# A change to a kernel

A Trainium2 kernel in raw Bass for eight cores. Each change is traced through the code before it is run; then its result is given, and at the end why.

## The inputs

From the reference program:

~~~python
D_MODEL = 1024
BATCH = 32
SEQ = 256
DEPTH = 4
DEC_BATCH = 2
DEC_SEQ = 2048
PAST_LEN = 256
GRID_W = 64
N_HEADS = 8
HEAD_DIM = 64
ATTN_WIDTH = N_HEADS * HEAD_DIM
CONV_WIDTH = D_MODEL // 2
CONV_K = 3
D_FF = 4 * D_MODEL
WIN_R = 8
WIN_C = 16
Q_BLOCK = 128
IN_COLS = 3 * ATTN_WIDTH + 3 * CONV_WIDTH + 2 * D_MODEL
SPLIT_POINTS = (ATTN_WIDTH, 2 * ATTN_WIDTH, 3 * ATTN_WIDTH,
                3 * ATTN_WIDTH + CONV_WIDTH, 3 * ATTN_WIDTH + 2 * CONV_WIDTH,
                3 * ATTN_WIDTH + 3 * CONV_WIDTH, 3 * ATTN_WIDTH + 3 * CONV_WIDTH + D_MODEL)
SCALE = HEAD_DIM ** -0.5
ALPHA = (2.0 * DEPTH) ** 0.25
BETA = (8.0 * DEPTH) ** -0.25
LN_EPS = 1e-5
def setup_inputs(seed: int = 0) -> dict:
    key = jax.random.key(seed)
    ks = jax.random.split(key, 32)
    n = jax.random.normal
    f32 = jnp.float32
    d = D_MODEL
    return {
        'x_prompt': n(ks[0], (BATCH, SEQ, d), f32),
        'x_sample': n(ks[1], (DEC_BATCH, DEC_SEQ, d), f32),
        'cache_k': n(ks[2], (DEC_BATCH, DEPTH, N_HEADS, PAST_LEN, HEAD_DIM), f32),
        'cache_v': n(ks[3], (DEC_BATCH, DEPTH, N_HEADS, PAST_LEN, HEAD_DIM), f32),
        'c': n(ks[4], (DEC_BATCH, d), f32),
        'c_ctx': n(ks[5], (d,), f32),
        'w_mod': n(ks[6], (DEPTH, d, 6 * d), f32) * (0.5 * d ** -0.5),
        'b_mod': n(ks[7], (DEPTH, 6 * d), f32) * 0.01,
        'w_in': n(ks[8], (DEPTH, d, IN_COLS), f32) * d ** -0.5,
        'rpb': n(ks[9], (DEPTH, N_HEADS, 2 * WIN_R - 1, 2 * WIN_C - 1), f32) * 0.5,
        'conv_w': n(ks[10], (DEPTH, CONV_K, CONV_WIDTH), f32) * CONV_K ** -0.5,
        'conv_b': n(ks[11], (DEPTH, CONV_WIDTH), f32) * 0.01,
        'w_attn_proj': n(ks[12], (DEPTH, ATTN_WIDTH, d), f32) * ATTN_WIDTH ** -0.5,
        'w_conv_proj': n(ks[13], (DEPTH, CONV_WIDTH, d), f32) * CONV_WIDTH ** -0.5,
        'w_o': n(ks[14], (DEPTH, d, d), f32) * (BETA * d ** -0.5),
        'ln1_g': 1.0 + 0.01 * n(ks[15], (DEPTH, d), f32),
        'ln1_b': 0.01 * n(ks[16], (DEPTH, d), f32),
        'w1': n(ks[17], (DEPTH, d, D_FF), f32) * d ** -0.5,
        'b1': 0.01 * n(ks[18], (DEPTH, D_FF), f32),
        'w2': n(ks[19], (DEPTH, D_FF, d), f32) * (BETA * D_FF ** -0.5),
        'b2': 0.01 * n(ks[20], (DEPTH, d), f32),
        'ln2_g': 1.0 + 0.01 * n(ks[21], (DEPTH, d), f32),
        'ln2_b': 0.01 * n(ks[22], (DEPTH, d), f32),
    }
~~~

## The kernel

This version passes the check below. Parts that the changes do not touch are left out, as marked.

~~~python
import numpy as np
from contextlib import ExitStack
import concourse.bass as bass
import concourse.mybir as mybir
from concourse.bass_utils import run_bass_kernel_spmd
F32 = mybir.dt.float32
BF16 = mybir.dt.bfloat16
AF = mybir.ActivationFunctionType
ALU = mybir.AluOpType
D = 1024
DEPTH = 4
H = 8
HD = 64
# ... lines 14 to 24 left out
TS = (256, 768, 1280, 0, 1792)
TN = (512, 512, 512, 256, 192)
# ... lines 27 to 34 left out
QBLK = 14
UNITS = ("A0", "A1", "A2", "A3", "A4", "A5", "U0", "U1", "U2", "U3", "G0", "G1", "G2", "G3", "G4", "G5", "G6", "B0", "B1", "M0", "M1", "M2")
UNITS_OF = {"k": ("A0", "A1"), "v": ("A4", "A2"), "q": ("A3", "A5"), "u": ("A0", "A1"), "cg": ("A4", "A2"),
            "ga0": ("A0", "A1"), "bg": ("A4", "A2"), "ap0": ("A3",), "ga1": ("B0", "B1"), "ap1": ("A5",),
            "gc0": ("A0", "A1"), "cp0": ("A3",), "gc1": ("A4", "A2"), "cp1": ("A5",), "wo": ("U0", "U1", "U2", "U3")}
W1_UNITS = (("A0", "A1", "A4", "A2"), ("U2", "U3", "G0", "G1"))
MOD_UNITS = ("G6", "M0", "M1", "M2")
# ... lines 42 to 47 stand in the diff
CO = {}
_at = 0
for _n, _w in (("bmod", 192), ("l1g", 32), ("l1b", 32), ("l2g", 32), ("l2b", 32), ("b1", 128), ("b2", 32), ("cw", 48),
               ("cb", 16), ("ctxb", 1), ("cond", 16), ("flag", 8)):
    CO[_n] = _at
    _at += _w
NCONST = _at
class Counts:
# ... lines 56 to 58 left out
    def sig(self, sem, *names, by=1):
        self.reached[sem] = self.reached.get(sem, 0) + by
        for n in names:
            self.events[n] = (sem, self.reached[sem])
        return self.sems[sem], by
    def at(self, *name):
        if self.table is None:
            return self.sems["pe_out"], 1
        sem, value = self.table[name]
        return self.sems[sem], value
class Ring:
# ... lines 70 to 76 left out
    def before(self, *name):
        k = self.place[name] - self.n
        return self.order[k] if k >= 0 else None
class Places:
    def __init__(self):
        self.last, self.had, self.where = {}, {}, {}
        self.turn = 0
    def take(self, places, *name):
        self.where[name] = tuple(places)
        self.had[name] = [self.last[p] for p in places if p in self.last]
        for p in places:
            self.last[p] = name
# ... lines 89 to 97 left out
def tile_steps(l, t):
    if t == 3:
        return [([("k", 0, 0, 256, 0), ("k", 1, 0, 256, 256)], [], 512)]
    n = TN[t]
    if t == 4:
        both = [([("x", 0, 0, n, 0), ("x", 1, 0, n, n)], [], 2 * n)]
        groups = ((0, 1, 2), (3, 4))
    else:
        both = [([("x", c, 0, n, 0)], [], n) for c in range(2)]
# ... lines 107 to 112 left out
    steps = []
    for g in groups:
# ... lines 115 to 129 left out
        steps.append((pieces, masks, off))
    return both + steps
def beats(l):
    steps = []
    for hp in range(4):
        for t in full_tiles(l):
            ts = tile_steps(l, t)
            for n, (pieces, masks, cols) in enumerate(ts):
                steps.append((hp, t, pieces, masks, cols, n == 0, n == len(ts) - 1))
    groups = [(kind, cc, t) for kind in ("u", "cg") for t, _ in z_tiles(l) for cc in range(4)]
    mods = list(range(4, 12)) if l == 0 else []
    units = []
    for n, w in enumerate(groups):
        if n < 4 * len(mods) and n % 4 == 3:
            units += [("mod", 0, mods[n // 4], 0), ("mod", 0, mods[n // 4], 1)]
        units += [w + (0,), w + (1,)]
    share = [3 if b >= 2 and steps[b - 2][5] else 1 for b in range(len(steps))]
    total, upto, between = sum(share), 0, []
    for b in range(len(steps)):
# ... lines 149 to 156 left out
def plan():
    bank, unit = Places(), Places()
    R = {"p": Ring(NPB), "pt": Ring(NPT), "sc": Ring(NSC)}
# ... lines 160 to 172 left out
    def kv(l, t, n, norm):
# ... lines 174 to 185 left out
    for l in range(DEPTH):
        tiles = full_tiles(l)
        last = tiles[-1]
        kvt = kv_tiles(l)
# ... lines 190 to 193 left out
        for n, (t, nk) in enumerate(kvt):
            kv(l, t, nk, full_tiles(l - 1)[-1] if n == 0 and l else None)
        for hp in range(4):
# ... lines 197 to 200 left out
        steps, between = beats(l)
# ... lines 202 to 225 left out
        for half in range(2):
# ... lines 227 to 236 left out
        for half in range(2):
# ... lines 238 to 283 left out
        if l + 1 == DEPTH:
            sums(l, 2, last)
            scratch(l, 2, last)
    return bank, unit, R
def emit(table):
    nc = bass.Bass("TRN2", target_bir_lowering=False)
    def din(name, shape, dt=F32):
        return nc.dram_tensor(name, list(shape), dt, kind="ExternalInput").ap()
    def dout(name, shape):
        return nc.dram_tensor(name, list(shape), F32, kind="ExternalOutput").ap()
    x_d = [din(f"x{t}", [128, 8 * TN[t]]) for t in range(5)]
# ... lines 295 to 306 left out
    y_o = [dout(f"y{t}", [128, 8 * TN[t]]) for t in range(4)]
    kT_o = dout("kT_out", [DEPTH, 512, NOUT])
    v_o = dout("v_out", [DEPTH, NOUT, 512])
    xs_d = [nc.dram_tensor(f"xs{t}", [128, 8 * TN[t]], F32).ap() for t in range(4)]
# ... lines 311 to 315 left out
    GK = sb("GK", [128, 14336], BF16)
# ... lines 317 to 331 left out
    XB = X[:, :].bitcast(BF16)
    SC = [SCR[:, 512 * i:512 * (i + 1)] for i in range(NSC)]
    MS = [X[:, 896 * i:896 * (i + 1)] for i in range(2)]
    EM = [XB[:, at_:at_ + 7168].rearrange("p (h f) -> p h f", h=2) for at_ in (3584, 24576)]
    V = XB[:, 10752:10752 + 13056].rearrange("p (c h f) -> p c h f", c=17, h=4)
    KT = GK[:, 0:8704].rearrange("p (h t) -> p h t", h=4)
# ... lines 338 to 352 left out
    sig, at = C.sig, C.at
    bank, unit, R = plan()
    def ps(*name):
        b = bank.where[name][0]
        return PS[b // 2][:, (b % 2) * 512:(b % 2) * 512 + 512]
# ... lines 358 to 361 left out
    pt = lambda *n: PT[R["pt"].slot(*n)]
    sc = lambda *n: SC[R["sc"].slot(*n)]
    xt = lambda t: X[:, XOFF[t]:XOFF[t] + 8 * TN[t]].rearrange("p (c n) -> p c n", c=8)
    cst = lambda n, i: CST[:, CO[n] + i:CO[n] + i + 1]
    cond = lambda t: 1 if t == 3 else 0
    der = lambda kind, t, c: DER[:, kind, cond(t), c:c + 1]
    tok = lambda t, n=None: slice(TS[t], TS[t] + (n or TN[t]))
    g1v = lambda t, c: GE[:, c, :] if t == 4 else GA[:, c, tok(t)]
    WIN_COLS = {"q": 0, "k": 512, "v": 1024, "u": 1536, "bg": 2048, "cg": 2560, "ga0": 3072, "ga1": 3584, "gc0": 4096, "gc1": 4608}
    def vslot(chunk):
        return (chunk - 2) % 17
# ... lines 373 to 375 left out
        if t == 3:
            return Z[:, cc, shift:shift + 256]
        b = 258 * (1 + 2 * t)
        return Z[:, cc, b:b + 516].rearrange("p (s w) -> p s w", w=258)[:, :, shift:shift + 256]
    def like_z(ap, t):
        return ap.rearrange("p (s w) -> p s w", w=256) if t < 3 else ap
    def tensor_program(e):
# ... lines 383 to 388 stand in the diff
            nk = 4 * len(halves)
            for kc in range(nk) if part is None else range(4 * part, 4 * part + 4):
                w = wunit(*halves[kc // 4])[:, kc % 4, :]
                if chunks:
                    e.wait_ge(*at(*chunks, kc))
                mm = e.matmul(ps(*name)[:, 0:n], lhsT=lhs(w, kc), rhs=rhs(w, kc), start=(kc == 0), stop=(kc == nk - 1))
            return mm
# ... lines 396 to 398 left out
        def mod_half_group(l, g, half):
            if half == 0:
                for kh in range(2):
                    e.wait_ge(*at("w", "mod", l, g, kh))
                claim("mod", l, g)
            for fl in (2 * half, 2 * half + 1):
                for kc in range(8):
                    mm = e.matmul(ps("mod", l, g)[:, 2 * fl:2 * fl + 2],
                                  lhsT=wunit("mod", l, g, kc // 4)[:, kc % 4, fl * 128:(fl + 1) * 128], rhs=SCB[:, kc, :],
                                  start=(kc == 0), stop=(kc == 7))
            if half:
                mm.then_inc(*sig("pe_out", ("w_read", "mod", l, g, 0), ("w_read", "mod", l, g, 1), ("psg", "mod", l, g)))
        def kv(l, t, n, last, norm):
# ... lines 412 to 417 left out
            for i in range(4):
                mm = group(("k", l, t, i), n, wk, lambda w, kc: w[:, i * 128:(i + 1) * 128], lambda w, kc: HM[:, kc, tok(t, n)],
                           chunks=("h", l, t) if t < 4 and i == 0 else None)
                mm.then_inc(*sig("pe_out", ("psg", "k", l, t, i), *([("w_read",) + w for w in wk] if last and i == 3 else [])))
# ... lines 422 to 425 left out
            for i in range(n // 128):
                mm = group(("v", l, t, i), 512, wv, lambda w, kc: HM[:, kc, TS[t] + i * 128:TS[t] + (i + 1) * 128], lambda w, kc: w)
                mm.then_inc(*sig("pe_out", ("psg", "v", l, t, i),
                                 *([("w_read",) + w for w in wv] if last and i == n // 128 - 1 else [])))
        def q_group(l, hp, t, last):
# ... lines 431 to 433 left out
            mm = group(("q", l, hp, t), TN[t], wq, lambda w, kc: w[:, hp * 128:(hp + 1) * 128], lambda w, kc: HM[:, kc, tok(t)])
            mm.then_inc(*sig("pe_out", ("psg", "q", l, hp, t), *([("w_read",) + w for w in wq] if last else [])))
        def z_group(kind, l, cc, t, n, half, first, last):
            wz = [(kind, l, 0), (kind, l, 1)]
            if first:
                loaded(*wz)
            mm = group((kind, l, cc, t), n, wz, lambda w, kc: w[:, cc * 128:(cc + 1) * 128], lambda w, kc: HM[:, kc, tok(t, n)],
                       half)
            if half:
                mm.then_inc(*sig("pe_out", ("psg", kind, l, cc, t), *([("w_read",) + w for w in wz] if last else [])))
        def attention(l):
            steps, between = beats(l)
            tiles = full_tiles(l)
            zt = z_tiles(l)
            e.wait_ge(*at("kctx", l))
# ... lines 449 to 460 stand in the diff
                    claim("s", l, b)
                    if first:
                        e.wait_ge(*at("q", l, hp, t))
                    pair = PS[b % 2]
                    for src, idx, q0, q1, off in pieces:
                        for h in range(2):
                            lo, hi = 64 * h, 64 * h + 64
                            if src == "k":
                                lhs = KT[lo:hi, hp, idx * 128:(idx + 1) * 128]
                            else:
                                lhs = KCX[lo:hi, hp, idx * 128:(idx + 1) * 128]
# ... lines 472 to 478 stand in the diff
                    prob = PB[R["p"].slot(l, b - 2)]
                    if first:
                        claim("acc", l, hp, t, 0)
                        claim("acc", l, hp, t, 1)
                    for n, (src, idx, q0, q1, off) in enumerate(pieces):
                        begin, end = first and n == 0, last and n == len(pieces) - 1
                        for part in range(2):
                            for h in range(2):
                                if part:
                                    lhs = ONES[:, 0:64]
                                elif src == "k":
                                    lhs = V[:, vslot(idx), hp, 128 * h:128 * h + 64]
                                else:
                                    lhs = VCX4[:, idx, hp, 128 * h:128 * h + 64]
                                mm = e.matmul(ps("acc", l, hp, t, part)[64 * h:64 * h + 64, q0:q1], lhsT=lhs,
                                              rhs=prob[:, h, off:off + q1 - q0], start=begin, stop=end)
                        if end:
# ... lines 496 to 503 stand in the diff
                for half in range(2):
                    wg = [(f"{gn}{half}", l, 0), (f"{gn}{half}", l, 1)]
                    wp = [(f"{pn}{half}", l, 0)]
                    wb = [("bg", l, 0), ("bg", l, 1)]
                    for t in tiles:
                        n = TN[t]
                        end = t == tiles[-1]
                        for ol in range(4):
                            oc = half * 4 + ol
                            if t == 0 and ol == 0:
                                loaded(*wg)
                            mm = group((gn, l, t, oc), n, wg, lambda w, kc: w[:, ol * 128:(ol + 1) * 128],
                                       lambda w, kc: HM[:, kc, tok(t)])
                            mm.then_inc(*sig("pe_out", ("psg", gn, l, t, oc),
                                             *([("w_read",) + w for w in wg] if end and ol == 3 else [])))
                            if rnd == 0 and half == 1:
                                if t == 0 and ol == 0:
                                    loaded(*wb)
                                mm = group(("bg", l, t, ol), n, wb, lambda w, kc: w[:, ol * 128:(ol + 1) * 128],
                                           lambda w, kc: HM[:, kc, tok(t)])
                                mm.then_inc(*sig("pe_out", ("psg", "bg", l, t, ol),
                                                 *([("w_read",) + w for w in wb] if end and ol == 3 else [])))
                            if t == 0 and ol == 0:
                                loaded(*wp)
                            if half == 0 and ol == 0:
                                e.wait_ge(*(at("attn", l, 3, t) if rnd == 0 else at("bgz", l, t, 3)))
                            mm = group((pn, l, t, oc), n, wp, lambda w, kc: w[:, ol * 128:(ol + 1) * 128],
                                       lambda w, kc: QA[:, kc, tok(t)] if rnd == 0 else zview(kc, t, 1))
                            mm.then_inc(*sig("pe_out", ("psg", pn, l, t, oc), *([("proj", l, rnd)] if end and oc == 7 else []),
                                             *([("w_read",) + w for w in wp] if end and ol == 3 else [])))
        def wo(l, t, last, norm):
# ... lines 535 to 538 left out
            for oc in range(8):
                if norm is not None and oc == 4:
                    ln_sums(l, 1, norm)
                mm = group(("wo", l, t, oc), TN[t], ww[oc // 4], lambda w, kc: w[:, (oc % 4) * 128:(oc % 4) * 128 + 128],
                           lambda w, kc: g1v(t, kc))
                mm.then_inc(*sig("pe_out", ("psg", "wo", l, t, oc), *([("wo", l, t)] if oc == 7 else []),
                                 *([("w_read",) + w for w in ww[0] + ww[1]] if last and oc == 7 else [])))
        def ln_sums(l, which, t):
            n = TN[t]
            claim("sum", l, which, t)
            claim("sq", l, which, t)
            for c in range(8):
                e.wait_ge(*at("ys", l, which, t, c))
                ys = YS2[:, c, 0:n] if which == 2 else g1v(t, c)
                e.matmul(ps("sum", l, which, t)[:, 0:n], lhsT=ONES[:, :], rhs=HM[:, c, tok(t)], start=(c == 0), stop=(c == 7))
                mm = e.matmul(ps("sq", l, which, t)[:, 0:n], lhsT=ONES[:, :], rhs=ys, start=(c == 0), stop=(c == 7))
            mm.then_inc(*sig("pe_out", ("psg", "sum", l, which, t), ("psg", "sq", l, which, t)))
        def w1(l, g, t, last, norm=None):
# ... lines 557 to 559 left out
            for fc in range(8):
                if norm is not None and fc == 4:
                    ln_sums(l, 1, norm)
                mm = group(("w1", l, g, t, fc), TN[t], ww[fc // 4], lambda w, kc: w[:, (fc % 4) * 128:(fc % 4) * 128 + 128],
                           lambda w, kc: HM[:, kc, tok(t)], chunks=("h2", l, t) if g == 0 and fc == 0 else None)
                mm.then_inc(*sig("pe_out", ("psg", "w1", l, g, t, fc),
                                 *([("w_read",) + w for w in ww[0] + ww[1]] if last and fc == 7 else [])))
        def w2(l, g, t, k, last, norm):
# ... lines 568 to 571 left out
            for oc in range(8):
                if norm is not None and oc == 4:
                    ln_sums(l, 2, norm)
                mm = group(("w2", l, g, t, oc), TN[t], ww[oc // 4], lambda w, kc: w[:, (oc % 4) * 128:(oc % 4) * 128 + 128],
                           lambda w, kc: HID[k % 2][:, kc, 0:TN[t]])
                mm.then_inc(*sig("pe_out", ("psg", "w2", l, g, t, oc), *([("ff_read", l, k)] if oc == 7 else []),
                                 *([("w_read",) + w for w in ww[0] + ww[1]] if last and oc == 7 else [])))
        def mod_half(l, k):
            m = mod_halves(l, k)
            if m:
                mod_half_group(l + 1, *m)
        e.wait_ge(*at("cond"))
        e.wait_ge(*at("ones"))
        for g in range(4):
            mod_half_group(0, g, 0)
            mod_half_group(0, g, 1)
        for l in range(DEPTH):
            tiles = full_tiles(l)
            kvt = kv_tiles(l)
            for n, (t, nk) in enumerate(kvt):
                kv(l, t, nk, n == len(kvt) - 1, full_tiles(l - 1)[-1] if n == 0 and l else None)
# ... lines 593 to 597 left out
            for n, t in enumerate(tiles):
# ... lines 599 to 601 left out
            for k, (g, t) in enumerate(items):
# ... lines 603 to 608 left out
    def scalar_program(e):
        def staged(name, n):
            freed = R["sc"].before(*name)
            if freed:
                if freed[0] in "kv":
                    e.wait_ge(*at("stg_out", *freed))
                else:
                    e.wait_ge(*at("sc_read", *freed))
            e.activation(out=sc(*name)[:, 0:n], in_=ps(*name)[:, 0:n], func=AF.Identity).then_inc(
                *sig("act_out", ("stg",) + name))
# ... lines 619 to 632 stand in the diff
                e.wait_ge(*(at("spill", l - 1, x) if l else at("h", 0, x)))
            e.activation(out=V[:, vslot(TS[t] // 128 + i), :, :].rearrange("p h (s f) -> p h s f", s=3)[:, :, 0:3:2, :],
                         in_=ps(*name).rearrange("p (h s f) -> p h s f", h=4, s=2), func=AF.Identity).then_inc(
                *sig("act_out", ("psg_read",) + name, *([("v_in", l)] if last else [])))
        def load_em(l, hp, n):
            h, qt = n // 4, n % 4
            k = (l, hp * 2 + h, qt)
            e.wait_ge(*at("ms", *k))
            if n == 0 and hp <= 1:
                for x in ((0, 1), (3,))[hp]:
                    e.wait_ge(*(at("spill", l - 1, x) if l else at("h", 0, x)))
                if hp == 1 and l <= 1:
                    e.wait_ge(*at("h", l, 4))
            if n == 0 and hp >= 2:
                e.wait_ge(*at("em_read", l, hp - 2))
            e.activation(out=EM[hp % 2][:, h, qt * QBLK * 64:(qt + 1) * QBLK * 64], in_=MS[n % 2], func=AF.Exp).then_inc(
                *sig("act_out", ("ms_read",) + k, ("em", l, hp)))
        def attention(l):
            steps, between = beats(l)
# ... lines 652 to 661 stand in the diff
                    hp, t = steps[b - 3][0], steps[b - 3][1]
                    n = TN[t]
                    freed = R["sc"].before("rden", l, hp, t)
                    if freed[0] in "kv":
                        e.wait_ge(*at("stg_out", *freed))
                    else:
                        e.wait_ge(*at("sc_read", *freed))
                    rd = sc("rden", l, hp, t)
                    e.wait_ge(*at("psg", "acc", l, hp, t))
                    e.activation(out=rd[:, 0:n], in_=ps("acc", l, hp, t, 1)[:, 0:n], func=AF.Ln).then_inc(
                        *sig("act_out", ("den_ln", l, hp, t), ("psg_read", "acc", l, hp, t, 1)))
                    e.wait_ge(*at("den_ln", l, hp, t))
                    e.activation(out=rd[:, 0:n], in_=rd[:, 0:n], func=AF.Exp, scale=-1.0).then_inc(
                        *sig("act_out", ("rden", l, hp, t)))
                if b < nb:
                    hp, t, pieces, masks, cols, first, last = steps[b]
                    freed = R["p"].before(l, b)
                    if freed:
                        e.wait_ge(*at("p_read", *freed))
                    e.wait_ge(*at("psg", "s", l, b))
                    pair = PS[b % 2][:, :].rearrange("p (e n) -> p e n", e=2)[:, :, 0:cols]
                    prob = PB[R["p"].slot(l, b)][:, :, 0:cols]
                    if pieces[0][0] == "x":
                        e.activation(out=prob, in_=pair, func=AF.Exp, bias=cst("ctxb", 0), scale=SCALE).then_inc(
                            *sig("act_out", ("e", l, b), ("p", l, b), ("psg_read", "s", l, b)))
                    elif not masks:
                        e.activation(out=prob, in_=pair, func=AF.Exp, scale=SCALE).then_inc(
                            *sig("act_out", ("e", l, b), ("p", l, b), ("psg_read", "s", l, b)))
# ... lines 690 to 696 stand in the diff
        def gates(l):
            tiles = full_tiles(l)
            for rnd, gn in enumerate(("ga", "gc")):
                for half in range(2):
                    for t in tiles:
                        for ol in range(4):
                            oc = half * 4 + ol
                            freed = R["pt"].before(gn, l, t, oc)
                            if freed:
                                e.wait_ge(*at("pt_read", *freed))
                            e.wait_ge(*at("psg", gn, l, t, oc))
                            e.activation(out=pt(gn, l, t, oc)[:, 0:TN[t]], in_=ps(gn, l, t, oc)[:, 0:TN[t]],
                                         func=AF.Sigmoid).then_inc(
                                *sig("act_out", (gn, l, t, oc), ("psg_read", gn, l, t, oc)))
        def ybys(l, which, t, c):
            n = TN[t]
# ... lines 713 to 715 left out
            if which == 2 and c == 0 and t != 0:
                ts = full_tiles(l)
                e.wait_ge(*at("psg", "sq", l, 2, ts[ts.index(t) - 1]))
            ys = YS2[:, c, 0:n] if which == 2 else g1v(t, c)
            e.activation(out=HM[:, c, tok(t)], in_=xt(t)[:, c, :], func=AF.Identity).then_inc(*sig("act_out"))
            e.activation(out=ys, in_=xt(t)[:, c, :], func=AF.Square).then_inc(*sig("act_out", ("ys", l, which, t, c)))
        def rstd(l, which, t):
            n = TN[t]
            buf = sc("rstd", l, which, t)
            e.wait_ge(*at("var", l, which, t))
            e.activation(out=buf[:, 0:n], in_=buf[:, 0:n], func=AF.Ln, bias=EPSC[:, 0:1], scale=1.0).then_inc(
                *sig("act_out", ("var_ln", l, which, t)))
            e.wait_ge(*at("var_ln", l, which, t))
            e.activation(out=buf[:, 0:n], in_=buf[:, 0:n], func=AF.Exp, scale=-0.5).then_inc(
                *sig("act_out", ("rstd", l, which, t)))
        def modulated(l, which, t, c):
# ... lines 732 to 735 left out
            e.activation(out=HM[:, c, tok(t)], in_=xt(t)[:, c, :], func=AF.Identity, bias=der(k + 1, t, c),
                         scale=der(k, t, c)).then_inc(*sig("act_out", names + (c,), names))
        def square(l, k, fc):
# ... lines 739 to 742 left out
            e.activation(out=HID[k % 2][:, fc, 0:TN[t]], in_=pt("w1", l, g, t, fc)[:, 0:TN[t]], func=AF.Square).then_inc(
                *sig("act_out", ("ff", l, g, t, fc), ("pt_read", "w1", l, g, t, fc)))
        def mlp(l):
            tiles = full_tiles(l)
            nt = len(tiles)
            for n, t in enumerate(tiles):
# ... lines 749 to 762 left out
            for k, (g, t) in enumerate(items):
                n = tiles.index(t)
                end = k + 1 == len(items)
                if not end and k >= 1:
# ... lines 767 to 770 left out
                if g == 3:
                    for c in range(8):
                        ybys(l, 2, t, c)
                        if n >= 2 and end:
# ... lines 775 to 777 left out
        def ln_tail(l):
            tiles = full_tiles(l)
            kvt = kv_tiles(l + 1) if l + 1 < DEPTH else ()
            for n in range(max(2, len(kvt))):
                if n == 1:
                    rstd(l, 2, tiles[-1])
                for c in range(10):
                    if c < 8 and n < len(kvt):
                        kv_evict(l + 1, n, c)
                    if c >= 2 and n < 2:
                        modulated(l, 2, tiles[len(tiles) - 2 + n], c - 2)
                if n < min(4, len(kvt)):
                    load_em(l + 1, 0, 2 * n)
                    load_em(l + 1, 0, 2 * n + 1)
        def kv_evict(l, n, c):
            kvt = kv_tiles(l)
            t, nk = kvt[n]
            end = n == len(kvt) - 1
            if c < 4:
                k_evict(l, t, c, nk, end and c == 3)
            elif c - 4 < nk // 128:
                v_evict(l, t, c - 4, end and c - 4 == nk // 128 - 1)
        e.wait_ge(*at("const"))
        e.activation(out=SCB[:, :, :], in_=CST[:, CO["cond"]:CO["cond"] + 16].rearrange("p (k n) -> p k n", k=8),
                     func=AF.Silu).then_inc(*sig("act_out", ("cond",)))
        for n in range(len(kv_tiles(0))):
            for c in range(8):
                kv_evict(0, n, c)
            if n < 4:
                load_em(0, 0, 2 * n)
                load_em(0, 0, 2 * n + 1)
        for l in range(DEPTH):
            attention(l)
# ... lines 811 to 813 left out
    def vector_program(e):
        def mod_in(l, g):
            e.wait_ge(*at("psg", "mod", l, g))
            b0 = CO["bmod"] + l * 48 + g * 4
            e.tensor_tensor(out=MODV[:, l % 2, g * 4:g * 4 + 4, :], in0=ps("mod", l, g)[:, 0:8].rearrange("p (f k) -> p f k", k=2),
                            in1=CST[:, b0:b0 + 4].unsqueeze(2).to_broadcast([128, 4, 2]), op=ALU.add).then_inc(
                *sig("dve_out", ("modv", l, g), ("psg_read", "mod", l, g)))
# ... lines 821 to 826 left out
            e.tensor_scalar_mul(out=DER[:, 2, :, :], in0=modv(l, 2), scalar1=1.0 / ALPHA).then_inc(*sig("dve_out", ("g_mix", l)))
            e.tensor_scalar_mul(out=DER[:, 5, :, :], in0=modv(l, 5), scalar1=1.0 / ALPHA).then_inc(*sig("dve_out", ("g_ff", l)))
# ... lines 829 to 833 left out
            e.tensor_scalar_add(out=DER[:, 3, :, :], in0=modv(l, 4), scalar1=1.0).then_inc(*sig("dve_out", ("sc2", l)))
# ... lines 835 to 844 left out
            e.tensor_scalar_add(out=DER[:, 0, :, :], in0=modv(l, 1), scalar1=1.0).then_inc(*sig("dve_out", ("sc1", l)))
            e.wait_ge(*at("sc1", l))
            if l == 0:
                e.tensor_scalar_add(out=DER[:, 1, :, :], in0=modv(l, 0), scalar1=0.0).then_inc(*sig("dve_out", ("der_h", l)))
# ... lines 849 to 857 left out
        def attention(l):
            steps, between = beats(l)
            tiles = full_tiles(l)
            zt = z_tiles(l)
            nb = len(steps)
            def evict_between(units):
                for kind, cc, zt_, half in units:
                    if kind == "mod":
                        if half:
                            mod_in(0, zt_)
                    elif half:
                        n = dict(zt)[zt_]
                        src = like_z(ps(kind, l, cc, zt_)[:, 0:n], zt_)
                        dst = zview(cc, zt_, 1, n)
                        e.wait_ge(*at("psg", kind, l, cc, zt_))
                        if kind == "u":
                            e.tensor_copy(out=dst, in_=src).then_inc(
                                *sig("dve_out", ("u", l, cc, zt_), ("psg_read", kind, l, cc, zt_)))
                        else:
                            e.wait_ge(*at("u", l, cc, zt_))
                            e.tensor_tensor(out=dst, in0=src, in1=dst, op=ALU.mult).then_inc(
                                *sig("dve_out", ("z", l), ("psg_read", kind, l, cc, zt_)))
            for hp in range(1, 4, 2):
                for t in tiles:
                    e.wait_ge(*at("psg", "q", l, hp, t))
                    e.tensor_copy(out=QA[:, hp, tok(t)], in_=ps("q", l, hp, t)[:, 0:TN[t]]).then_inc(
                        *sig("dve_out", ("q", l, hp, t), ("psg_read", "q", l, hp, t)))
            for b in range(nb + 3):
                if b < nb:
                    evict_between(between[b])
                if b >= 3 and steps[b - 3][6]:
                    hp, t = steps[b - 3][0], steps[b - 3][1]
                    n = TN[t]
                    e.wait_ge(*at("rden", l, hp, t))
                    e.tensor_tensor(out=QA[:, hp, tok(t)], in0=ps("acc", l, hp, t, 0)[:, 0:n],
                                    in1=sc("rden", l, hp, t)[:, 0:n], op=ALU.mult).then_inc(
                        *sig("dve_out", ("attn", l, hp, t), ("psg_read", "acc", l, hp, t, 0), ("sc_read", "rden", l, hp, t)))
                if b >= nb:
                    continue
                hp, t, pieces, masks, cols, first, last = steps[b]
                if masks:
                    e.wait_ge(*at("em", l, hp))
                    e.wait_ge(*at("e", l, b))
                    prob = PB[R["p"].slot(l, b)]
# ... lines 902 to 906 left out
        def halo(l):
# ... lines 908 to 911 left out
            e.tensor_tensor(out=zb[:, :, 1:7, 0], in0=zb[:, :, 0:6, 256], in1=fl(0, 6), op=ALU.mult).then_inc(*sig("dve_out"))
            if l <= 1:
                e.tensor_tensor(out=Z[:, :, EZ], in0=zb[:, :, 6, 256], in1=CST[:, CO["flag"] + 6:CO["flag"] + 7].to_broadcast([128, 4]),
                                op=ALU.mult).then_inc(*sig("dve_out"))
                e.tensor_tensor(out=zb[:, :, 6, 257], in0=Z[:, :, EZ + 1], in1=CST[:, CO["flag"] + 6:CO["flag"] + 7].to_broadcast([128, 4]),
                                op=ALU.mult).then_inc(*sig("dve_out"))
            else:
                e.memset(Z[:, :, EZ - 1:EZ], 0.0).then_inc(*sig("dve_out"))
# ... lines 920 to 925 stand in the diff
            freed = R["sc"].before("conv", l, t, cc)
            if freed[0] in "kv":
                e.wait_ge(*at("stg_out", *freed))
            s = like_z(sc("conv", l, t, cc)[:, 0:n], t)
            e.tensor_scalar(out=s, in0=zview(cc, t, 1), scalar1=CST[:, wb + 1:wb + 2], scalar2=cst("cb", l * 4 + cc),
                            op0=ALU.mult, op1=ALU.add).then_inc(*sig("dve_out", ("conv_mid", l, t, cc)))
            e.wait_ge(*at("conv_mid", l, t, cc))
# ... lines 933 to 937 left out
        def gates(l):
            tiles = full_tiles(l)
            for half in range(2):
                for t in tiles:
                    n = TN[t]
                    for ol in range(4):
                        oc = half * 4 + ol
                        if half == 1:
                            conv(l, t, ol)
                            e.wait_ge(*at("conv", l, t, ol))
                            e.wait_ge(*at("psg", "bg", l, t, ol))
                            e.tensor_tensor(out=zview(ol, t, 1), in0=like_z(ps("bg", l, t, ol)[:, 0:n], t),
                                            in1=like_z(sc("conv", l, t, ol)[:, 0:n], t), op=ALU.mult).then_inc(
                                *sig("dve_out", ("bgz", l, t, ol), ("psg_read", "bg", l, t, ol), ("sc_read", "conv", l, t, ol)))
                        e.wait_ge(*at("ga", l, t, oc))
                        e.wait_ge(*at("psg", "ap", l, t, oc))
                        e.tensor_tensor(out=g1v(t, oc), in0=ps("ap", l, t, oc)[:, 0:n], in1=pt("ga", l, t, oc)[:, 0:n],
                                        op=ALU.mult).then_inc(
                            *sig("dve_out", ("g_attn", l, t, oc), ("psg_read", "ap", l, t, oc), ("pt_read", "ga", l, t, oc)))
            for half in range(2):
                for t in tiles:
                    n = TN[t]
                    for ol in range(4):
                        oc = half * 4 + ol
                        freed = R["pt"].before("gconv", l, t, oc)
                        if freed:
                            e.wait_ge(*at("pt_read", *freed))
                        tmp = pt("gconv", l, t, oc)
                        e.wait_ge(*at("gc", l, t, oc))
                        e.wait_ge(*at("psg", "cp", l, t, oc))
                        e.tensor_tensor(out=tmp[:, 0:n], in0=ps("cp", l, t, oc)[:, 0:n], in1=pt("gc", l, t, oc)[:, 0:n],
                                        op=ALU.mult).then_inc(
                            *sig("dve_out", ("gconv", l, t, oc), ("psg_read", "cp", l, t, oc), ("pt_read", "gc", l, t, oc)))
# ... lines 971 to 973 left out
        def residual(l, which, name, t, oc, kind, after=None):
            if after:
                e.wait_ge(*at(*after))
            e.wait_ge(*at("psg", *name))
            e.scalar_tensor_tensor(out=xt(t)[:, oc, :], in0=ps(*name)[:, 0:TN[t]], scalar=der(kind, t, oc), in1=xt(t)[:, oc, :],
                                   op0=ALU.mult, op1=ALU.add).then_inc(
                *sig("dve_out", ("x_sum", l, which, t, oc), ("psg_read",) + name, ("x_acc",) + name))
        def ln_chain(l, which, t):
            n = TN[t]
            mean, var, sq = (sc(x, l, which, t)[:, 0:n] for x in ("mean", "rstd", "nmr"))
            for x in ("mean", "rstd", "nmr"):
                freed = R["sc"].before(x, l, which, t)
                if freed and freed[0] in "kv":
                    e.wait_ge(*at("stg_out", *freed))
            e.wait_ge(*at("psg", "sum", l, which, t))
            e.tensor_scalar_mul(out=mean, in0=ps("sum", l, which, t)[:, 0:n], scalar1=1.0 / D).then_inc(
                *sig("dve_out", ("mean", l, which, t), ("psg_read", "sum", l, which, t)))
            e.wait_ge(*at("mean", l, which, t))
            e.tensor_tensor(out=sq, in0=mean, in1=mean, op=ALU.mult).then_inc(*sig("dve_out", ("mean_sq", l, which, t)))
            e.wait_ge(*at("mean_sq", l, which, t))
            e.scalar_tensor_tensor(out=var, in0=ps("sq", l, which, t)[:, 0:n], scalar=1.0 / D, in1=sq, op0=ALU.mult,
                                   op1=ALU.subtract).then_inc(
                *sig("dve_out", ("var", l, which, t), ("psg_read", "sq", l, which, t)))
        def ln_shift(l, which, t):
            n = TN[t]
            mean, rs, nmr = (sc(x, l, which, t)[:, 0:n] for x in ("mean", "rstd", "nmr"))
            e.wait_ge(*at("rstd", l, which, t))
            e.scalar_tensor_tensor(out=nmr, in0=mean, scalar=-1.0, in1=rs, op0=ALU.mult, op1=ALU.mult).then_inc(
                *sig("dve_out", ("nmr", l, which, t), ("sc_read", "mean", l, which, t)))
        def ln_apply(l, which, t, c):
            n = TN[t]
# ... lines 1005 to 1007 left out
            e.tensor_tensor(out=x, in0=x, in1=sc("rstd", l, which, t)[:, 0:n], op=ALU.mult).then_inc(
                *sig("dve_out", ("x_rstd", l, which, t, c), ("sc_read", "rstd", l, which, t)))
            e.wait_ge(*at("x_rstd", l, which, t, c))
            e.tensor_tensor(out=x, in0=x, in1=sc("nmr", l, which, t)[:, 0:n], op=ALU.add).then_inc(
                *sig("dve_out", ("x_norm", l, which, t, c), ("sc_read", "nmr", l, which, t)))
        def relu(l, g, t, fc):
            freed = R["pt"].before("w1", l, g, t, fc)
            if freed:
                e.wait_ge(*at("pt_read", *freed))
            e.wait_ge(*at("psg", "w1", l, g, t, fc))
            e.tensor_scalar(out=pt("w1", l, g, t, fc)[:, 0:TN[t]], in0=ps("w1", l, g, t, fc)[:, 0:TN[t]],
                            scalar1=cst("b1", l * 32 + g * 8 + fc), scalar2=0.0, op0=ALU.add, op1=ALU.max).then_inc(
                *sig("dve_out", ("relu", l, g, t, fc), ("psg_read", "w1", l, g, t, fc)))
# ... lines 1021 to 1024 left out
        def mlp(l):
# ... lines 1026 to 1028 left out
            for n, t in enumerate(tiles):
# ... lines 1030 to 1044 left out
            for k, (g, t) in enumerate(items):
# ... lines 1046 to 1073 left out
        for t in range(5):
            e.wait_ge(*at("x", t))
            for c in range(8):
                e.tensor_scalar(out=HM[:, c, tok(t)], in0=xt(t)[:, c, :], scalar1=der(0, t, c), scalar2=der(1, t, c),
                                op0=ALU.mult, op1=ALU.add).then_inc(*sig("dve_out", ("h", 0, t, c), ("h", 0, t)))
            if t == 4:
                e.wait_ge(*at("xk"))
                for c in range(8):
# ... lines 1082 to 1087 stand in the diff
            mlp(l)
    def gpsimd_program(e):
        def load(wd, l, r0, c0, *name):
            for freed in unit.had[name]:
                e.wait_ge(*at("w_read", *freed))
            e.dma_start(out=wunit(*name), in_=wd[l, r0:r0 + 512, c0:c0 + 512].rearrange("(k p) n -> p k n", p=128)).then_inc(
                *sig(wsem(*name), ("w",) + name, by=16))
# ... lines 1095 to 1097 left out
        def load_ctx(l):
            e.dma_start(out=KCX[:, :, :], in_=kctx_d[l]).then_inc(*sig("kctx_in", ("kctx", l), by=16))
            e.dma_start(out=VCX[:, :].rearrange("p (c n) -> p c n", c=2), in_=vctx_d[l]).then_inc(
                *sig("vctx_in", ("vctx", l), by=16))
# ... lines 1102 to 1113 left out
        def load_mod(l, g, kh):
            load(wmod_d, l, kh * 512, g * 512, "mod", l, g, kh)
# ... lines 1116 to 1128 left out
        for l in range(DEPTH):
# ... lines 1130 to 1165 left out
            e.wait_ge(*at("psg", "sq", l, 1, tiles[-1]))
# ... lines 1167 to 1186 left out
    def sync_program(e):
        def kv_out(l, t):
            for w in "kv":
                for i in range(4 if w == "k" else TN[t] // 128):
                    k = R["sc"].slot(w, l, t, i)
                    e.wait_ge(*at("stg", w, l, t, i))
                    if w == "k":
                        e.dma_start(out=kT_o[l, i * 128:(i + 1) * 128, tok(t)], in_=SC[k][:, 0:TN[t]]).then_inc(
                            *sig(f"stage{k}", ("stg_out", w, l, t, i), by=16))
                    else:
                        e.dma_start(out=v_o[l, TS[t] + i * 128:TS[t] + (i + 1) * 128, :], in_=SC[k][:, :]).then_inc(
                            *sig(f"stage{k}", ("stg_out", w, l, t, i), by=16))
        def spill(l, t):
            e.wait_ge(*at("x_next", l, 2, t, 7))
            e.dma_start(out=xs_d[t][:, :], in_=X[:, XOFF[t]:XOFF[t] + 8 * TN[t]]).then_inc(
                *sig(f"spill{t}", ("spill", l, t), by=16))
        def tables(l, hp, first, count):
            for n in range(first, first + count):
                k = (l, hp * 2 + n // 4, n % 4)
                if hp == 0 and n == 0:
                    e.wait_ge(*(at("spill", l - 1, 0) if l else at("h", 0, 0)))
# ... lines 1208 to 1212 left out
        def back(l, t):
            src = x_d[t] if l == 0 or t == 4 else xs_d[t]
            if l:
                e.wait_ge(*at("spill", l - 1, t))
            e.dma_start(out=X[:, XOFF[t]:XOFF[t] + 8 * TN[t]], in_=src[:, :]).then_inc(
                *sig(f"x_in{t}", ("x_back", l, t), by=16))
        e.dma_start(out=CST[:, :], in_=const_d[:, :]).then_inc(*sig("const_in", ("const",), by=16))
        for t in range(5):
# ... lines 1221 to 1223 left out
            e.dma_start(out=X[:, XOFF[t]:XOFF[t] + 8 * TN[t]], in_=x_d[t][:, :]).then_inc(*sig(f"x_in{t}", ("x", t), by=16))
        e.dma_start(out=XK, in_=xk_d[:, :].rearrange("p (c n) -> p c n", c=8)).then_inc(*sig("kv_x_in", ("xk",), by=16))
# ... lines 1226 to 1246 left out
        for t in range(4):
            e.wait_ge(*at("x_next", DEPTH - 1, 2, t, 7))
            e.dma_start(out=y_o[t][:, :], in_=X[:, XOFF[t]:XOFF[t] + 8 * TN[t]]).then_inc(*sig("y_out", ("y",), by=16))
        e.wait_ge(*at("y"))
        for k in range(NSC):
            last = [n for n in R["sc"].order if R["sc"].slot(*n) == k and n[0] in "kv"][-1]
            e.wait_ge(*at("stg_out", *last))
# ... lines 1254 to 1290 left out
    for c, (j0, j1), at, base in places:
# ... lines 1292 to 1312 left out
def kernel(x_prompt, x_sample, cache_k, cache_v, c, c_ctx, w_mod, b_mod, w_in, rpb, conv_w, conv_b,
# ... lines 1314 to 1321 left out
    for core in range(NCORES):
# ... lines 1323 to 1365 left out
    R = res.results
# ... lines 1367 to 1373 left out
    nk = np.empty((32, DEPTH, H, 256, HD), np.float32)
    nv = np.empty((32, DEPTH, H, 256, HD), np.float32)
    cut = TOP_ROWS * 64
    for core in range(NCORES):
# ... lines 1378 to 1389 left out
~~~

## The check

Each version is built for the chip and then run in the instruction-level simulator with its race detector on. The run must end, and the outputs must be finite and agree with the reference within bounds. A version can fail by a data race, a semaphore race, a deadlock, NaN or inf, wrong values, a read of memory that it has not written, or a refusal by the build. The simulator fills memory that was never written with NaN and refuses most reads of bytes that still belong to an earlier tile.

## Change 1, to the kernel above

~~~diff
--- before.py
+++ after.py
@@ -42,6 +42,7 @@
 MOD_AT = 3
 W2_UNITS = (("A3", "A5", "U0", "U1"), ("G2", "G3", "G4", "G5"))
 NPB, NPT, NSC = 5, 6, 6
+STAGED_BY_DVE = (2, 3)
 SEMS = (("pe_out", "act_out", "dve_out", "pool_out", "const_in", "kv_x_in", "kctx_in", "vctx_in", "mask0", "mask1", "y_out")
         + tuple(f"x_in{t}" for t in range(5)) + tuple(f"spill{t}" for t in range(4))
         + tuple(f"stage{k}" for k in range(NSC)) + tuple("w_" + u for u in UNITS))
@@ -383,6 +384,8 @@
         def claim(*name):
             for freed in bank.had[name]:
                 e.wait_ge(*at("psg_read", *freed))
+                if freed[0] in ("k", "v") and freed[2] in STAGED_BY_DVE:
+                    e.wait_ge(*at("stg", *freed))
         def group(name, n, halves, lhs, rhs, part=None, chunks=None):
             if not part:
                 claim(*name)
@@ -449,12 +452,6 @@
             e.wait_ge(*at("vctx", l))
             e.wait_ge(*at("k_in", l))
             e.wait_ge(*at("v_in", l))
-            def dense(units):
-                for kind, i, j, half in units:
-                    if kind == "mod":
-                        mod_half_group(0, j, half)
-                    else:
-                        z_group(kind, l, i, j, dict(zt)[j], half, i == 0 and j == 0 and half == 0, i == 3 and j == zt[-1][0])
             for b in range(len(steps) + 2):
                 if b < len(steps):
                     hp, t, pieces, masks, cols, first, last = steps[b]
@@ -472,7 +469,11 @@
                             mm = e.matmul(pair[:, 512 * h + off:512 * h + off + q1 - q0], lhsT=lhs,
                                           rhs=QA[lo:hi, hp, TS[t] + q0:TS[t] + q1], start=True, stop=True)
                     mm.then_inc(*sig("pe_out", ("psg", "s", l, b)))
-                    dense(between[b][:1])
+                    for kind, i, j, half in between[b]:
+                        if kind == "mod":
+                            mod_half_group(0, j, half)
+                        else:
+                            z_group(kind, l, i, j, dict(zt)[j], half, i == 0 and j == 0 and half == 0, i == 3 and j == zt[-1][0])
                 if b >= 2:
                     hp, t, pieces, masks, cols, first, last = steps[b - 2]
                     e.wait_ge(*at("p", l, b - 2))
@@ -496,8 +497,6 @@
                             mm.then_inc(*sig("pe_out", ("psg", "acc", l, hp, t), ("p_read", l, b - 2), ("pv", l)))
                     if not last:
                         mm.then_inc(*sig("pe_out", ("p_read", l, b - 2)))
-                if b < len(steps):
-                    dense(between[b][1:])
         def gates(l):
             tiles = full_tiles(l)
             for rnd, (gn, pn) in enumerate((("ga", "ap"), ("gc", "cp"))):
@@ -619,14 +618,14 @@
         def k_evict(l, t, i, n, last):
             name = ("k", l, t, i)
             e.wait_ge(*at("psg", *name))
-            if t < 4:
+            if t < 2:
                 staged(name, n)
             e.activation(out=KT[:, i, tok(t, n)], in_=ps(*name)[:, 0:n], func=AF.Identity).then_inc(
                 *sig("act_out", ("psg_read",) + name, *([("k_in", l)] if last else [])))
         def v_evict(l, t, i, last):
             name = ("v", l, t, i)
             e.wait_ge(*at("psg", *name))
-            if t < 4:
+            if t < 2:
                 staged(name, 512)
             if (t, i) in ((0, 0), (1, 3)):
                 x = 1 if t == 0 else 2
@@ -652,10 +651,12 @@
             tiles = full_tiles(l)
             nb = len(steps)
             for hp in range(0, 4, 2):
-                for t in tiles:
+                for n, t in enumerate(tiles):
                     e.wait_ge(*at("psg", "q", l, hp, t))
                     e.activation(out=QA[:, hp, tok(t)], in_=ps("q", l, hp, t)[:, 0:TN[t]], func=AF.Identity).then_inc(
                         *sig("act_out", ("q", l, hp, t), ("psg_read", "q", l, hp, t)))
+                    if n < 4:
+                        load_em(l, 1, 2 * hp + n)
             starts = [b for b in range(nb) if steps[b][5] and steps[b][1] == 0] + [nb]
             for b in range(nb + 3):
                 if b >= 3 and steps[b - 3][6]:
@@ -690,7 +691,7 @@
                     else:
                         e.activation(out=prob, in_=pair, func=AF.Exp, scale=SCALE).then_inc(
                             *sig("act_out", ("e", l, b), ("psg_read", "s", l, b)))
-                    if hp < 3:
+                    if 1 <= hp < 3:
                         at_b = b - starts[hp]
                         if at_b % 2 == 0 and at_b < 16:
                             load_em(l, hp + 1, at_b // 2)
@@ -920,6 +921,14 @@
             e.tensor_tensor(out=zb[:, :, 0:6, 257], in0=zb[:, :, 1:7, 1], in1=fl(0, 6), op=ALU.mult).then_inc(
                 *sig("dve_out", ("halo", l)))
             e.wait_ge(*at("halo", l))
+        def kv_staged(l):
+            for t in STAGED_BY_DVE:
+                for name, n in [(("k", l, t, i), TN[t]) for i in range(4)] + [(("v", l, t, i), 512) for i in range(TN[t] // 128)]:
+                    freed = R["sc"].before(*name)
+                    if freed:
+                        e.wait_ge(*at(*(("stg_out",) if freed[0] in "kv" else ("sc_read",)), *freed))
+                    e.wait_ge(*at("psg", *name))
+                    e.tensor_copy(out=sc(*name)[:, 0:n], in_=ps(*name)[:, 0:n]).then_inc(*sig("dve_out", ("stg",) + name))
         def conv(l, t, cc):
             n = TN[t]
             wb = CO["cw"] + (l * 4 + cc) * 3
@@ -1082,6 +1091,7 @@
                     e.tensor_scalar(out=HM[:, c, NFULL:NKV], in0=XK[:, c, :], scalar1=der(0, t, c), scalar2=der(1, t, c),
                                     op0=ALU.mult, op1=ALU.add).then_inc(*sig("dve_out", ("h", 0, t)))
         for l in range(DEPTH):
+            kv_staged(l)
             attention(l)
             derive(l)
             gates(l)
~~~

### Trace

**Step 1. Hunks in order.**
- New constant `STAGED_BY_DVE = (2, 3)`.
- PE `claim`: for a freed k or v group of tile 2 or 3, a second wait, `at("stg", *freed)`.
- PE `attention`: `dense` goes. All of `between[b]` now runs after the scores and before the PV part of beat b; formerly unit 0 ran before PV and the rest after.
- ACT `k_evict`, `v_evict`: `staged` runs for t < 2 instead of t < 4.
- ACT `attention`: `load_em(l, 1, ...)` moves into the q eviction loop; the in-beat loads keep hp 1 and 2 only.
- DVE: new `kv_staged(l)` copies PSUM to `sc(*name)` for tiles 2 and 3 and signals `stg` on `dve_out`. It is called before `attention(l)`.

**Step 2. Names and counts of the staged groups.** Is every moved event produced once and under the same name? Names are `("k", l, t, i)`, so `freed[2]` is t. Tile 2 gives k 0..3 at 512 columns and v 0..3 at 512: eight. Tile 3 gives k 0..3 at 256 and v 0..1: six. `kv_out` asks for i in 0..3 for k and `TN[t] // 128` for v, which is 4 and 2. ACT still produces tiles 0 and 1. `sig` records the semaphore with the value, so `at("stg", ...)` follows the event to `dve_out`. The sync queue needs no edit. This closes.

**Step 3. Operand legality.** `e.tensor_copy(out=sc(*name)[:, 0:n], in_=ps(*name)[:, 0:n])` has one PSUM input and an SBUF output on VectorE, with n at most 512. `kT_out` is a float32 output, and the SC buffer type is the one ACT already wrote. Legal.

**Step 4. Staging slots.** Could DVE overwrite a slot still being sent out? NSC is 6, so the slot's previous owner is six ring places back. DVE waits on `stg_out` of a k or v owner, or `sc_read` of any other. If tile 2 directly follows tile 1 in the ring, k(2,0) waits on v(1,2), which ACT staged and sync sent. The ring fill and `kv_tiles` are left out. `kv_staged` visits 2 then 3; if the ring had 3 before 2, DVE would wait on its own later copy. Nothing printed says so, and the layer 0 h loop runs 0 to 4 in order. Later owners (`rden`, `conv`, `mean`) wait on `stg_out`, which follows the DVE `stg`. No overwrite is found.

**Step 5. PE overwriting a bank that DVE still reads.** `psg_read` for k and v still comes only from ACT, after its KT or V copy. The DVE copy may end later. The added `e.wait_ge(*at("stg", *freed))` covers it, and every printed bank entry (`group`, `mod_half_group`, `ln_sums`, scores, acc) goes through `claim`. PE writes are ordered after both readers.

**Step 6. The two readers against each other.** For k(l,2,0), ACT does `e.wait_ge(*at("psg", *name))` and then `e.activation(out=KT[...], in_=ps(*name)[:, 0:n])`. DVE does `e.wait_ge(*at("psg", *name))` and then `tensor_copy` from the same `ps(*name)`. Both start from the same PE increment.

Does some other wait order them? The DVE waits are `psg` and the release of a slot six places back. On the k(2,0) example that is v(1,2), which ACT staged before its k(2,0) read, so it says nothing about that read's end. ACT `k_evict` for t = 2 has no wait on `dve_out` beyond `psg`; the V copy waits on h or spill only at (0,0) and (1,3). On tile 3, k(3,i) and v(3,i) have the same shape. No semaphore goes from the ACT copy to the DVE copy or back.

Both read all 128 partitions of one bank. The Trainium skill's PSUM page says that two different engines on one bank and quadrant at once raise a collision, ScalarE read with VectorE read included, and that colliding readers mostly get wrong data. The hardware does not stall one of them.

Was this pair in the earlier code? There ACT made both copies on its own queue, one after the other. The acc banks are split by part: DVE reads part 0, ACT part 1. The gates likewise read ga on ACT and ap on DVE, under separate names. Fourteen groups per layer now have unordered readers. This stays open as a fault.

**Step 7. Can the copies really meet in time?** In layer 0 DVE reaches `kv_staged` after its h loop. PE fills tile 2 only after earlier groups, and `chunks` makes k(0,t,0) wait for h. DVE can be waiting at `psg` of k(0,2,0) together with ACT; the same increment releases both. For later groups each engine moves at its own pace. Overlap is possible and nothing forbids it.

**Step 8. Deadlock through the new claim.** In layer l ≥ 1, DVE must finish `mlp(l-1)` before `kv_staged(l)`. Its last LN needs the sums that PE issues in the first kv tile, and `rstd`, which ACT issues after evicting that tile. The first tile appears to be 0, whose banks need no DVE `stg` of this layer. `stg_out` of tile 1 comes from sync after ACT staging. Sync's ordering lines are left out, but no printed wait closes a cycle.

**Step 9. Units before PV.** At beat b DVE runs `evict_between(between[b])` and then frees acc of step b-3. PE now issues all those units before claiming the next acc, so the evictions can proceed. DVE reaches beat b after mask work on b-1, which needs s(b-1), already issued. The P ring of 5 asks for PV of b-5, issued at beat b-3. The bank plan lines are left out; if a unit's bank had belonged to that same beat's acc it would hang, but nothing printed shows that.

**Step 10. Mask loads.** For hp = 0, n = 0..3 gives 0..3; for hp = 2 it gives 4..7: all eight provided there are at least four tiles, and four tiles are spilled and output. The order of `ms` buffers `n % 2` is kept. `load_em` keeps its waits on `spill(l-1, 3)` or `h(0, 3)`, and on `h(l, 4)` for l ≤ 1. With these waits kept, moving the loads earlier takes no buffer unguarded.

**Step 11. Weighing.** Ring order and bank plan are possible faults without a printed cause. The fault that stands is the unordered ACT and DVE reading of one PSUM bank in `k_evict`/`v_evict` and `kv_staged`. No wait prevents it on any schedule, though a detector that weighs only writes would let it by. The forecast is a PSUM bank conflict, first met at tile 2 of layer 0, with a real chance that reads against reads are not reported.

Verdict before the run: it fails with a data race (chance of passing: 42 in 100).

### Result

The version failed with a data race.

~~~text
PsumBankConflict: PSUM bank conflict (core 0): DVE READ(PS3) and the earlier Activation READ(PS3) both use PSUM bank 6, partitions 0-31, and nothing orders them: the earlier instruction is Activation instruction #38 and engine DVE is only synchronized with Activation instructions through #24.
Prior Instruction I-26165 : ACT Activation out=[dt.bfloat16@GK_set+1280:[[14336, 128], [1, 512]]] in=[dt.float32@PS3_set:[[1024, 128], [1, 512]], 0, 1, 0] func=ActivationFunctionType.Identity  update:S[s_act_out]++1
Current Instruction I-31757 : DVE TensorCopy out=[dt.float32@SCR_set+2048:[[3072, 128], [1, 512]]] in=[dt.float32@PS3_set:[[1024, 128], [1, 512]]]  update:S[s_dve_out]++1
~~~

## Trying a fix

Step 6 found this fault. Activation #38 reads k(0,2,0) into `KT` (GK+1280, `TS[2]`) while the DVE `TensorCopy` reads PS3, bank 6. #24 staged k(1,2), the ring place six back, not v(1,2). The DVE copy needs ACT's `psg_read`, which cures all fourteen groups.

~~~diff
--- before.py
+++ after.py
@@ -928,5 +928,5 @@
                     if freed:
                         e.wait_ge(*at(*(("stg_out",) if freed[0] in "kv" else ("sc_read",)), *freed))
-                    e.wait_ge(*at("psg", *name))
+                    e.wait_ge(*at("psg_read", *name))
                     e.tensor_copy(out=sc(*name)[:, 0:n], in_=ps(*name)[:, 0:n]).then_inc(*sig("dve_out", ("stg",) + name))
         def conv(l, t, cc):
~~~

ACT signals `psg_read` on the KT or V copy itself, after its own `psg` wait, so the DVE copy follows both the matmul and the ACT read; `claim` still holds PE for `stg`. The new risk is a cycle, but no printed ACT eviction of tiles 2 and 3 waits on `kv_staged` except through PE's claims of earlier groups. The left-out bank plan, with all units now before PV, and the sync order behind the earlier mask loads could still hide a deadlock. Chance of passing: 77 in 100.

The patched version passed the check.

The run confirms that making DVE wait for ACT's `psg_read` orders all fourteen pairs of copies per layer, and that the deadlock feared in the forecast does not occur. The patched version was not run on a chip. The patch cures the fault. It gives up the overlap of the two copies of one group; DVE still does the staging, and the moved mask loads and units stay. No other printed place needs mending.

## Why change 1 failed

The deciding rule is in the message and in the Trainium skill's PSUM page: two different engines on one bank and quadrant must be ordered, reads included. Before the change ACT made both copies of each k and v group of tiles 0 to 3, so its own queue kept the two reads apart.

A chip could be harmed too, where the two reads overlap in time: the PSUM page measured ScalarE and VectorE reads of one bank and quadrant colliding, and colliding readers mostly get wrong data.

The trace in hindsight. The forecast was right, and step 6 decided it.

Steps 4 and 6 are false where they say "k(2,0) waits on v(1,2)" and "On the k(2,0) example that is v(1,2)". That group is two places back in the ring, not six; k(1,2) is six back. The conclusion holds either way.

Step 11's doubt that a detector "that weighs only writes would let it by" is settled: read against read is reported.

Step 4's tile order was a condition; the counts fit it in layer 0. Steps 8, 9 and 10 rested partly on left-out lines: the sync order, the bank plan and the tile lists. The patched version keeps the moved mask loads and units and passed, so none of them stops the run.

To carry over. When a second engine takes over one of two reads of a PSUM bank, look for a wait between the two readers. Waits on their common producer, and on both before the bank is rewritten, do not order them.
